# A change to a kernel

A Trainium2 kernel in Tile. Each change is traced through the code before it is run; then its result is given, and at the end why.

## The inputs

From the reference program:

~~~python
D_MODEL = 1024
BATCH = 1
SEQ = 1024
DEPTH = 1
DEC_BATCH = 8
DEC_SEQ = 16
PAST_LEN = 256
CHUNK = 64
EPS = 1e-6
MLA_HEADS = 16
QK_NOPE = 64
QK_ROPE = 32
V_HEAD = 64
Q_LORA = 384
KV_LORA = 256
ROPE_THETA = 10000.0
MLA_SCALE = (QK_NOPE + QK_ROPE) ** -0.5
Q_BLOCK = 128
GM_CHUNK = 128
GM_GROUPS = 8
GM_WIDTH = 1024
GM_GROUP_DIM = GM_WIDTH // GM_GROUPS
N_MEM = 256
MEM_HEADS = 4
MEM_HEAD_DIM = 128
MEM_SCALE = MEM_HEAD_DIM ** -0.5
PEER_HEADS = 8
N_KEYS = 128
N_EXPERTS = N_KEYS * N_KEYS
PEER_TOPK = 16
PEER_QDIM = 256
PEER_HALF = PEER_QDIM // 2
PEER_BLOCK = 128
IN_TOTAL = Q_LORA + KV_LORA + QK_ROPE + 2 * GM_WIDTH + 2 * D_MODEL
kernel_name = 'hybrid_mla_gmlp_peer_stream_step'
~~~

The reference program's inputs, by name, type and shape:

~~~text
x_prompt: float32 [1, 1024, 1024]
x_sample: float32 [8, 16, 1024]
cache_mla_ckv: float32 [1, 8, 256, 256]
cache_mla_krope: float32 [1, 8, 256, 32]
cache_mem_k: float32 [1, 8, 256, 4, 128]
cache_mem_v: float32 [1, 8, 256, 4, 128]
mem_prompt: float32 [1, 256, 1024]
g_mix: float32 [1, 1024]
w_in: float32 [1, 1024, 4768]
g_q_lat: float32 [1, 384]
w_uq: float32 [1, 384, 1536]
g_qn: float32 [1, 64]
g_qr: float32 [1, 32]
g_kv_lat: float32 [1, 256]
g_kr: float32 [1, 32]
w_uk: float32 [1, 256, 1024]
w_uv: float32 [1, 256, 1024]
g_kn: float32 [1, 64]
w_oa: float32 [1, 1024, 1024]
g_gm: float32 [1, 1024]
w_s: float32 [1, 8, 128, 128]
b_s: float32 [1, 8, 128]
w_ob: float32 [1, 1024, 1024]
w_o: float32 [1, 1024, 1024]
g_xattn: float32 [1, 1024]
g_mem: float32 [1, 1024]
w_cq: float32 [1, 1024, 512]
g_cq: float32 [1, 128]
w_ck: float32 [1, 1024, 512]
g_ck: float32 [1, 128]
w_cv: float32 [1, 1024, 512]
w_co: float32 [1, 512, 1024]
g_ffn: float32 [1, 1024]
w_pq: float32 [1, 1024, 2048]
sub_keys: float32 [1, 8, 2, 128, 128]
peer_u: float32 [1, 16384, 1024]
peer_v: float32 [1, 16384, 1024]
~~~

## The kernel

This version passes the check below. Parts that the changes do not touch are left out, as marked.

~~~python
from contextlib import ExitStack
import numpy as np
import concourse.bass as bass
import concourse.bacc as bacc
import concourse.tile as tile
from concourse import mybir
from concourse.bass_utils import run_bass_kernel_spmd
F32 = mybir.dt.float32
F32R = mybir.dt.float32r
BF = mybir.dt.bfloat16
I32 = mybir.dt.int32
U32 = mybir.dt.uint32
# ... lines 13 to 15 left out
PSUM = bass.MemoryType.PSUM
DRAM = bass.MemoryType.DRAM
P = 128
D = 1024
SEQ = 1024
NST, STOK, PAST = 8, 16, 256
NTILE = 9
SAMPLE = 8
H = 16
QLAT, KVLAT, ROPE, NOPE, QKD, VH = 384, 256, 32, 64, 96, 64
MH, MD, NMEM = 4, 128, 256
EPS = 1e-6
MLA_SCALE = float(96 ** -0.5)
MEM_SCALE = float(128 ** -0.5)
NEG = -1e30
PAIRS = [(0, 1, 0, 8), (1, 1, 0, 4), (2, 1, 0, 2), (3, 1, 0, 2), (4, 4, 0, 1),
# ... lines 32 to 38 stand in the diff
LAG = 6
A4 = 12
SB = 2
AB = 4
PLAG = (0, 2, 3)
GATHER = 1400.0
ROUTE = 4000.0
DEFER = 6000.0
RPACE = True
GB = 4
# ... lines 49 to 60 left out
def rope_tables():
    inv = (np.float32(10000.0) ** (-np.arange(16, dtype=np.float32) / np.float32(16))).astype(np.float32)
    pos = np.concatenate([np.arange(SEQ), np.tile(PAST + np.arange(STOK), NST)]).astype(np.float32)
# ... lines 64 to 66 left out
def layout(i):
# ... lines 68 to 72 left out
    past = f['cache_mla_ckv']
    a['past'] = np.concatenate([past.transpose(0, 2, 1).reshape(NST, 2, P, PAST).transpose(0, 2, 1, 3),
                                past.reshape(NST, 2, P, KVLAT).transpose(0, 2, 1, 3)], 2)
    a['kropeT'] = f['cache_mla_krope'].transpose(0, 2, 1)
    a['cmk'] = f['cache_mem_k'].transpose(2, 3, 0, 1)
    a['cmv'] = f['cache_mem_v'].reshape(NST, 2, P, MH, MD).transpose(3, 2, 0, 1, 4).reshape(MH, P, 16, MD)
    w = f['w_in']
    o = np.cumsum([0, QLAT, KVLAT + ROPE, D, D, D, D])
    a['w_cq_lat'] = w[:, o[0]:o[1]].reshape(2, 4, P, QLAT).transpose(0, 2, 1, 3)
    a['w_ckv'] = w[:, o[1]:o[2]].reshape(2, 4, P, KVLAT + ROPE).transpose(0, 2, 1, 3)
# ... lines 83 to 86 left out
    uq = f['w_uq'].reshape(QLAT, H, QKD)
    a['w_uq'] = pack(np.concatenate([uq[:, :, :NOPE].reshape(QLAT, -1), uq[:, :, NOPE:].reshape(QLAT, -1)], 1), 512)
    a['w_uk'] = pack(f['w_uk'], 1024)
    a['w_ukT'] = f['w_uk'].reshape(KVLAT, 2, 8 * NOPE).transpose(1, 2, 0).reshape(2, 8, NOPE, KVLAT).transpose(0, 2, 1, 3)
    a['w_uv'] = pack(f['w_uv'], 1024)
# ... lines 92 to 97 left out
    a['bs_s'] = np.tile(f['b_s'][:, None, :STOK], (1, NST, 1)).reshape(1, 8, P)
# ... lines 99 to 106 left out
    blk = np.where(np.arange(P)[:, None] // STOK == np.arange(P)[None] // STOK, 0.0, NEG).astype(np.float32)
# ... lines 108 to 113 left out
OUTS = {'y': (SEQ + P, D), 'ckv': (SEQ + P, KVLAT), 'kr': (SEQ + P, ROPE), 'mk': (NMEM, MH * MD),
# ... lines 115 to 117 left out
class Net:
    def __init__(self, ctx, tc, A, groups=GROUPS, peer=True, debug=None):
        self.tc, self.nc, self.A = tc, tc.nc, A
        self.groups, self.peer, self.debug = groups, peer, debug
        self.cp = self.pool(ctx, "const", 1)
        self.rt = self.pool(ctx, "experts", 4)
        self.gp = self.pool(ctx, "gather", LAG + 1)
        self.ps = self.pool(ctx, "psum", 2, space=PSUM)
        self.dr = self.pool(ctx, "dram", 1, space=DRAM)
        self.clock = self.gclock = self.rclock = self.tclock = 0.0
        self.busy, self.last = False, None
# ... lines 129 to 134 stand in the diff
        return ctx.enter_context(self.tc.tile_pool(name=name, bufs=bufs, **k))
    def mm(self, out, lhsT, rhs, share=1, **k):
        n = 1
        for d in rhs.shape[1:]:
            n *= d
        self.clock += max(n, 128) * (0.43 if rhs.dtype in (F32R, BF) else 1.69) / share
        i = self.nc.tensor.matmul(out, lhsT, rhs, **k)
        if self.busy:
            self.after(i)
        else:
            self.last = i
            self.pump()
    def after(self, i):
        if self.last is not None and PACE:
# ... lines 149 to 154 left out
    def pump(self):
# ... lines 156 to 162 left out
        while self.sclock <= self.clock:
            t = next(self.scatters, None)
            if t is None:
# ... lines 166 to 168 left out
        while self.gclock <= self.clock:
            t = next(self.stream)
            if t is None:
# ... lines 172 to 175 left out
    def step_route(self):
        t = next(self.routes[0])
        if t is None:
            if not self.tails:
                self.tclock = self.rclock
            self.tails.append(self.routes.pop(0))
        else:
            self.rclock += t
    def step_tail(self):
        try:
            self.tclock += next(self.tails[0]) * self.hurry
# ... lines 187 to 201 left out
    def finish_scatter(self):
        while self.spread < len(self.dense):
            self.busy = True
            t = next(self.scatters, None)
            self.busy = False
            if t is None and (self.routes or self.tails):
                self.force_route()
            elif t is not None:
# ... lines 210 to 212 left out
    def drain(self):
        self.busy = True
        while next(self.stream) is not None:
            pass
        self.busy = False
    def dma(self, out, in_):
        n = 4
        for d in out.shape:
            n *= d
        self.gclock += n / BANDWIDTH
        return self.nc.sync.dma_start(out, in_)
    store = dma
    def mid(self, name, n=1024):
        return self.a4.tile([P, 1024], F32, name=name, tag="a4")[:, :n]
    def spare(self, name):
        return self.sm.tile([P, 3 * TMAX], F32, name=name, tag="cqT", bufs=1)
    def small(self, name, n, tag, bufs):
        return self.sm.tile([P, n], F32, name=name, tag=tag, bufs=bufs)
    def psum(self, tag, name):
        return self.ps.tile([P, 512], F32, name=name, tag=tag, bufs=4 if tag == "mm" else 2)
    def weight(self, key, c):
        src = self.A[key][c]
        k, n = src.shape[1:]
        w = self.wp.tile([P, 2048], F32, name="w", tag="w")
        v = w[:, :k * n].rearrange("p (k n) -> p k n", k=k)
        self.dma(v, src)
        return v
    def rows(self, key, off, n):
# ... lines 241 to 247 stand in the diff
    def rstd(self, ss, m):
        nc = self.nc
        r = self.small("rs", 48, "rstd", 6)[:, :m]
        nc.scalar.activation(r, ss, AF.Sqrt, bias=self.eps)
        nc.vector.reciprocal(r, r)
        return r
    def mmN(self, out, xT, i, w, k0=0, start=True, stop=True):
        K = w.shape[1]
        for k in range(K):
            self.mm(out, xT[:, k0 + k, i * P:(i + 1) * P], w[:, k, :],
# ... lines 258 to 262 left out
    def transposes(self, src, parts, dst, scale=None):
        for c in range(0, len(src), 4):
            m = min(4, len(src) - c)
            pt = self.psum("tr", "pt")
            for k in range(m):
                self.tr(pt[:parts, k * P:k * P + P], src[c + k])
            o, s = dst[:, c:c + m, :], pt[:parts, :m * P].rearrange("p (k t) -> p k t", k=m)
            self.copy(o, s) if scale is None else self.copy(o, s, scale=scale)
    def flip(self, x, n):
# ... lines 272 to 274 left out
    def squares(self, ss, x):
        junk = self.mid("junk")
        self.nc.scalar.activation(junk, x, AF.Square, scale=1.0 / 32, accum_out=ss)
    def normT(self, xs, ss, gain, dst, spill=None):
        nc, n = self.nc, len(xs)
        r = self.rstd(ss[:, :n], n)
        for i, x in enumerate(xs):
            xn = self.mid("xn")
            self.copy(xn, x, scale=r[:, i:i + 1])
            if spill:
                spill(i, xn)
            for c in range(2):
                pt = self.psum("tr", "pt")
                for k in range(4):
                    self.tr(pt[:, k * P:k * P + P], xn[:, (4 * c + k) * P:(4 * c + k + 1) * P])
# ... lines 290 to 297 stand in the diff
        nc = self.nc
        cg, sg = self.rope[:, which, t, :], self.rope[:, which + 1, t, :]
        tmp = self.small("rtmp", 256, "rtmp", 1)[:, :heads * ROPE].rearrange("p (h r) -> p h r", h=heads)
        nc.vector.tensor_tensor(tmp[:, :, :16], xn[:, :, 16:], bc(sg[:, None, :16], [P, heads, 16]), op=ALU.mult)
        nc.vector.tensor_tensor(tmp[:, :, 16:], xn[:, :, :16], bc(sg[:, None, 16:], [P, heads, 16]), op=ALU.mult)
        nc.vector.tensor_tensor(out, xn, bc(cg[:, None, :], [P, heads, ROPE]), op=ALU.mult)
        nc.vector.tensor_tensor(out, out, tmp, op=ALU.add)
    def setup(self):
        nc, A, cp = self.nc, self.A, self.cp
# ... lines 307 to 310 left out
        self.eps = cp.tile([P, 1], F32, name="eps")
        nc.vector.memset(self.eps, EPS)
# ... lines 313 to 323 left out
        self.dma(gqk[:NOPE], A['gqk'])
        self.gq = cp.tile([P, 1], F32, name="gq")
        nc.vector.memset(self.gq[NOPE:QKD], MLA_SCALE)
        nc.vector.tensor_tensor(self.gq[:NOPE], gqk[:NOPE, 0:1], gqk[:NOPE, 1:2], op=ALU.mult)
        nc.vector.tensor_scalar(self.gq[:NOPE], self.gq[:NOPE], MLA_SCALE, None, op0=ALU.mult)
# ... lines 329 to 332 left out
        self.kd, self.vd = dt("kd", [QKD, H, NTILE, P]), dt("vd", [P, NTILE, D])
        self.own_c, self.own_r = dt("own_c", [P, KVLAT]), dt("own_r", [P, H])
        self.own_t, self.own_k = dt("own_t", [P, 2, P]), dt("own_k", [ROPE, P])
        self.qd = dt("qd", [QKD, H, NTILE, P])
# ... lines 337 to 341 left out
    def rope_tables(self, tiles):
        n = len(tiles)
        raw = self.mid("rope", 2 * n * ROPE).rearrange("p (a t r) -> p a t r", a=2, t=n)
        for i, t in enumerate(tiles):
            self.dma(raw[:, :, i], self.A['rope'][:, :, t])
        self.rope = self.small("rope", 4 * 3 * ROPE, "rope", 1)[:, :4 * n * ROPE].rearrange("p (a t r) -> p a t r", a=4, t=n)
        for k in range(4):
            self.nc.vector.tensor_tensor(self.rope[:, k], raw[:, k % 2],
                                         bc(self.g_rope[:, None, 32 * k:32 * k + 32], [P, n, ROPE]), op=ALU.mult)
    def kv_mm(self, ckvT, i, kr, vd, wk, wv):
        nc = self.nc
        ss = self.small("ssk", 16, "ssq", 6)
        kas = []
        for c in range(2):
            pk = self.psum("mm", "pk")
            self.mmN(pk, ckvT, i, wk[:, :, c * 512:(c + 1) * 512])
            p3 = pk.rearrange("p (h d) -> p h d", h=8)
            ka = self.mid("ka", 8 * QKD).rearrange("p (h d) -> p h d", h=8)
            self.copy(ka[:, :, :NOPE], p3)
            self.head_squares(ss[:, 8 * c:8 * c + 8], p3, 8, NOPE)
            nc.vector.tensor_copy(ka[:, :, NOPE:], bc(kr[:, None, :], [P, 8, ROPE]))
            kas.append(ka)
        vs = self.mid("vs")
        for c in range(2):
            pv = self.psum("mm", "pv")
            self.mmN(pv, ckvT, i, wv[:, :, c * 512:(c + 1) * 512])
            self.copy(vs[:, c * 512:(c + 1) * 512], pv)
        self.store(vd, vs)
        r = self.rstd(ss, 16)
        for c in range(2):
            nc.vector.tensor_tensor(kas[c][:, :, :NOPE], kas[c][:, :, :NOPE],
                                    bc(r[:, 8 * c:8 * c + 8, None], [P, 8, NOPE]), op=ALU.mult)
        return kas
    def heads_out(self, xas, dst, scale=None):
        for c, xa in enumerate(xas):
# ... lines 377 to 406 stand in the diff
        xs = []
        for i in range(2):
            x = self.mid("memx")
            self.dma(x, A['mem'][i * P:(i + 1) * P])
            self.squares(ss[:, i:i + 1], x)
            xs.append(x)
        mT = self.act_slot("mT", 256)
        self.normT(xs, ss, self.gc['mem'], mT)
        mkT = self.mid("mkT").rearrange("p (h t) -> p h t", h=MH)
# ... lines 416 to 418 left out
        wk = [self.weight('w_ck', c) for c in range(2)]
        for i in range(2):
            pk = self.psum("mm", "pmk")
            for c in range(2):
                self.mmN(pk[:, c * 256:(c + 1) * 256], mT, i, wk[c])
            ks = self.mid("mks", 512)
            self.copy(ks, pk)
            k3 = ks.rearrange("p (h d) -> p h d", h=MH)
            s2 = self.small("ssm", 16, "ssq", 6)[:, :MH]
            self.head_squares(s2, k3, MH, MD)
# ... lines 429 to 433 left out
        wv = [self.weight('w_cv', c) for c in range(2)]
        for i in range(2):
            pv = self.psum("mm", "pmv")
            for c in range(2):
                self.mmN(pv[:, c * 256:(c + 1) * 256], mT, i, wv[c])
            self.copy(mv[:, i], pv)
# ... lines 440 to 442 left out
    def inputs(self, tiles):
        ss = self.small("ssx", 4, "ss8", 4)
        xs = []
        for i, t in enumerate(tiles):
            x = self.mid("x")
            self.dma(x, self.A['x'][t * P:(t + 1) * P])
            self.squares(ss[:, i:i + 1], x)
            xs.append(x)
        return xs, ss
    def head(self, tiles, xs, ss):
        hT = self.act_slot("hT", P * len(tiles))
        self.normT(xs, ss, self.gc['mix'], hT)
        return hT
    def latents(self, tiles, hT):
        nc, n = self.nc, len(tiles)
        ss = self.small("ssl", 12, "ssl", 2)
        lat = [self.mid("lat", QLAT + KVLAT + ROPE) for _ in tiles]
        for key, o, m, parts in (('w_ckv', 384, 288, ((1, 0, 256), (2, 256, 32))), ('w_cq_lat', 0, 384, ((0, 0, 384),))):
            w = [self.weight(key, c) for c in range(2)]
            for i in range(n):
                pl = self.psum("mm", "pl")
                for c in range(2):
                    self.mmN(pl[:, :m], hT, i, w[c], 4 * c, start=c == 0, stop=c == 1)
                for k, p0, d in parts:
                    dst, src = lat[i][:, o + p0:o + p0 + d], pl[:, p0:p0 + d]
                    nc.scalar.activation(dst, src, AF.Square, scale=float(d) ** -0.5,
                                         accum_out=ss[:, 3 * i + k:3 * i + k + 1])
                    nc.vector.tensor_copy(dst, src)
        return lat, self.rstd(ss[:, :3 * n], 3 * n)
    def projections(self, tiles, hT, lat, r):
        nc, A = self.nc, self.A
        n, T = len(tiles), P * len(tiles)
        vgs = self.act_slot("vg", T)
        vg = [vgs.rearrange("p k t -> p (k t)")[:, i * D:(i + 1) * D] for i in range(n)]
        def zv(c):
            w = self.weight('w_zv', c)
            for i in range(n):
                pz = self.psum("mm", "pz")
                self.mmN(pz[:, :256], hT, i, w)
# ... lines 482 to 484 left out
        cqT = self.spare("cqT")[:, :3 * T].rearrange("p (k t) -> p k t", k=3)
        ckT = self.mid("ckT", 2 * T).rearrange("p (k t) -> p k t", k=2)
        krs = self.small("krs", 4 * ROPE, "krs", 2).rearrange("p (c r) -> p c r", c=4)
        for i, t in enumerate(tiles):
            l = lat[i]
            cq, ck, kr = l[:, :384], l[:, 384:640], l[:, 640:672]
# ... lines 491 to 496 left out
        for i, t in enumerate(tiles):
            l = lat[i]
            cq, ck, kr = l[:, :384], l[:, 384:640], l[:, 640:672]
            nc.vector.scalar_tensor_tensor(ck, ck, r[:, 3 * i + 1:3 * i + 2], self.g_kv, op0=ALU.mult, op1=ALU.mult)
            self.store(A['ckv'][t * P:(t + 1) * P], ck)
            if t == SAMPLE:
                self.store(self.own_c, ck)
            self.transposes([ck[:, k * P:(k + 1) * P] for k in range(2)], P, ckT[:, :, i * P:(i + 1) * P])
            nc.vector.tensor_scalar(kr, kr, r[:, 3 * i + 2:3 * i + 3], None, op0=ALU.mult)
            self.rotate(krs[:, i:i + 1, :], kr[:, None, :], i, 2, 1)
            self.store(A['kr'][t * P:(t + 1) * P], krs[:, i, :])
        def q_mm(i, t):
            qas = [self.mid("qa", 8 * QKD).rearrange("p (h d) -> p h d", h=8) for _ in range(2)]
            s2 = self.small("ssq", 32, "ssq2", 4)
            for c in range(3):
                pq = self.psum("mm", "pq")
                self.mmN(pq, cqT, i, wu[c])
                if c < 2:
                    p3 = pq.rearrange("p (h d) -> p h d", h=8)
                    self.copy(qas[c][:, :, :NOPE], p3)
                    self.head_squares(s2[:, 8 * c:8 * c + 8], p3, 8, NOPE)
                else:
                    p3 = pq.rearrange("p (h d) -> p h d", h=H)
                    for e in range(2):
                        self.copy(qas[e][:, :, NOPE:], p3[:, 8 * e:8 * e + 8])
                    self.head_squares(s2[:, 16:], p3, H, ROPE)
            rq = self.rstd(s2, 32)
            for c in range(2):
                qn, qr = qas[c][:, :, :NOPE], qas[c][:, :, NOPE:]
                nc.vector.tensor_tensor(qn, qn, bc(rq[:, 8 * c:8 * c + 8, None], [P, 8, NOPE]), op=ALU.mult)
                xr = self.small("xr", 256, "xr", 1).rearrange("p (h r) -> p h r", h=8)
                nc.vector.tensor_tensor(xr, qr, bc(rq[:, 16 + 8 * c:24 + 8 * c, None], [P, 8, ROPE]), op=ALU.mult)
                self.rotate(qr, xr, i, 0, 8)
            return qas
        wu = [self.weight('w_uq', c) for c in range(3)]
        qas = [q_mm(i, t) for i, t in enumerate(tiles)]
        wk, wv = self.weight('w_uk', 0), self.weight('w_uv', 0)
        kas = []
        for i, t in enumerate(tiles):
            if t == SAMPLE:
                so = self.small("so", H, "ssq", 6)
                co = ckT[:, :, i * P:(i + 1) * P]
                self.key_squares(so, co, wk)
                self.store(self.own_r, self.rstd(so, H))
                self.store(self.own_t, co)
                pt = self.psum("tr", "pt")
                self.tr(pt[:ROPE, :P], krs[:, i, :])
                kt = self.small("krT", 256, "sk", 2)[:ROPE, :P]
                self.copy(kt, pt[:ROPE, :P])
                self.store(self.own_k, kt)
                kas.append(None)
            else:
                kas.append(self.kv_mm(ckT, i, krs[:, i, :], self.vd[:, t], wk, wv))
# ... lines 550 to 554 left out
        ss = self.small("ssv", 4, "ss8", 4)
        for i in range(n):
            self.squares(ss[:, i:i + 1], vg[i])
        r = self.rstd(ss[:, :n], n)
        for i in range(n):
            nc.vector.tensor_scalar(vg[i], vg[i], r[:, i:i + 1], None, op0=ALU.mult)
        m = len([t for t in tiles if t != SAMPLE])
# ... lines 562 to 568 left out
        for c in range(4):
            w = self.weight('w_zu', c)
            for b in range(2):
                pz = self.psum("mm", "pz")
                self.mmT(pz[:, :T], hT, w, b)
                nc.scalar.activation(uT[:, 2 * c + b, :], pz[:, :T], AF.Gelu)
        if SAMPLE in tiles:
            i = tiles.index(SAMPLE)
# ... lines 577 to 584 left out
            for b in range(NST):
                self.dma(trs[b * STOK:(b + 1) * STOK, :, b * STOK:(b + 1) * STOK], A['wsT'][:STOK, :, :STOK])
# ... lines 587 to 589 left out
        bT = self.act_slot("bT", T)
        for g in range(8):
            pm = self.psum("mm", "pmix")
            for i, t in enumerate(tiles):
                self.mm(pm[:, i * P:(i + 1) * P], vg[i][:, g * P:(g + 1) * P],
                        trs[:, g, :] if t == SAMPLE else trp[:, g, :], start=True, stop=True)
            mx = self.small("mx", TMAX, "row", 2)
# ... lines 597 to 601 left out
            if SAMPLE in tiles:
# ... lines 603 to 605 left out
            if g % 2 == 0:
                wg = self.weight('w_gb', g // 2)
            pg = self.psum("mm", "pg")
            self.mmT(pg[:, :T], hT, wg, g % 2)
            nc.scalar.activation(bT[:, g, :], pg[:, :T], AF.Sigmoid)
        for c in range(4):
            wo = self.weight('w_ob', c)
            for b in range(2):
                po = self.psum("mm", "po")
                self.mmT(po[:, :T], uT, wo, b)
                nc.vector.tensor_tensor(bT[:, 2 * c + b, :], po[:, :T], bT[:, 2 * c + b, :], op=ALU.mult)
        return bT
    def gate(self, tiles, hT, sa):
        nc, T = self.nc, P * len(tiles)
        for c in range(4):
            w = self.weight('w_ga', c)
            for b in range(2):
                pg = self.psum("mm", "pg")
                for k in range(8):
                    self.mm(pg[:, :T], w[:, k, b * P:(b + 1) * P], hT[:, k, :], start=k == 0, stop=k == 7)
                    if k < 7:
                        yield
                nc.scalar.activation(sa[:, 2 * c + b, :], pg[:, :T], AF.Sigmoid)
                yield
    def softmax(self, chunks, name, pr=None):
        nc = self.nc
        m = self.small("smx", 8, "smx", 8)
        k = len(chunks)
        if pr is None:
# ... lines 635 to 640 left out
        for c, s in enumerate(chunks):
            w = s.shape[-1]
            nc.scalar.activation(pr[:, o:o + w], s, AF.Exp, bias=m[:, 0:1], accum_out=m[:, 4 + c:5 + c])
# ... lines 644 to 646 left out
        nc.vector.reciprocal(m[:, 6:7], m[:, 4:5])
        self.copy(pr[:, :o], pr[:, :o], scale=m[:, 6:7])
        return pr
    def pipeline(self, units, stages, lags):
        for s in range(len(units) + max(lags)):
            for f, l in zip(stages, lags):
                if 0 <= s - l < len(units):
                    f(units[s - l])
    def attend_prompt(self, tiles, oT, gate):
        nc = self.nc
        ts = [t for t in tiles if t != SAMPLE]
# ... lines 658 to 661 left out
        st, ld = {}, {}
        def load(l):
            hs = 2 * w * l
            qt = self.mid("qts").rearrange("p (h t k) -> p h t k", h=2 * w, k=P)
            self.dma(qt[:QKD, :, :n], self.qd[:, hs:hs + 2 * w, ts[0]:nk])
            kt = []
            for h in range(2):
                k = self.mid("kts").rearrange("p (h t k) -> p h t k", h=w, k=P)
                self.dma(k[:QKD, :, :nk], self.kd[:, hs + w * h:hs + w * (h + 1), :nk])
                kt += [k[:, e] for e in range(w)]
            vt = self.mid("vts").rearrange("p (t v) -> p t v", v=P * w)
            self.dma(vt[:, :nk], self.vd[:, :nk, l * w * P:(l + 1) * w * P])
            ld[l] = qt, kt, vt
        def scores(u):
            hp, i, h = u
            l, o = hp // w, hp % w
            if l not in ld:
                load(l)
            if 2 * (n * o + i) + h == n * w and l + 1 < H // 2 // w:
                load(l + 1)
# ... lines 682 to 685 left out
            for c in range(0, t + 1, 4):
# ... lines 687 to 692 left out
                chunks.append(s[:, :m * P])
            st[u] = self.softmax(chunks, "pr")
        def flip(u):
            st[u] = self.flip(st[u], ts[u[1]] + 1)
        def values(u):
            hp, i, h = u
            if not h:
                return
            vt, t = ld[hp // w][2][:, :, hp % w * P:], ts[i]
            po = self.psum('tr', "pov")
            for k in range(t + 1):
                for e in range(2):
                    self.mm(po[64 * e:64 * e + 64, :P], vt[:, k, 64 * e:64 * e + 64], st[hp, i, e][:, k, :], 2,
# ... lines 706 to 712 stand in the diff
        fill.due = 0.0
        units = [(hp, i, h) for hp in range(H // 2) for i in range(n) for h in range(2)]
        self.pipeline(units, (fill, scores, flip, values), (0,) + PLAG)
    def masked_q(self, qT, parts):
        s = qT.rearrange("p (g two t) -> p two g t", two=2, t=STOK)
        d = self.qm[:parts].rearrange("p b (g two t) -> p b two g t", two=2, t=STOK)
        for b in range(2):
            self.nc.vector.tensor_copy(d[:, b, b], s[:, b])
    def stream_scores(self, s, k, parts):
        for b in range(2):
# ... lines 723 to 739 stand in the diff
            wk = self.wp.tile([P, 2048], F32, name="wkT", tag="w").rearrange("p (h d) -> p h d", h=8)
# ... lines 741 to 747 stand in the diff
            qa = [self.mid("qa").rearrange("p (b h t) -> p b h t", b=NST, h=8) for _ in range(2)]
            for k in range(2):
                for g in range(2):
                    ps = self.psum("mm", "pqa")
                    for e in range(4):
                        h = 4 * g + e
                        self.mm(ps[:, e * P:(e + 1) * P], wk[NOPE:, h, k * P:(k + 1) * P], qq[NOPE:, h, :],
# ... lines 755 to 768 stand in the diff
                for c in range(3):
                    for k in range(2):
                        l = pa[:, k, c * P:(c + 1) * P] if c < 2 else ok[:, k, b * STOK:(b + 1) * STOK]
                        self.mm(s3[:l.shape[1], c], l, qa[k][:, b].rearrange("p h t -> p (h t)"),
                                start=k == 0, stop=k == 1)
                v = lambda x: x.rearrange("p c (h t) -> p c h t", h=8)
                nc.vector.tensor_tensor(v(tm[:, :2]), v(s3[:, :2]),
                                        bc(rp[:, 2 * b:2 * b + 2, hs, None], [P, 2, 8, STOK]), op=ALU.mult)
                nc.vector.tensor_tensor(v(tm[:STOK, 2:]), v(s3[:STOK, 2:]),
                                        bc(ro[:, b:b + 1, hs, None], [STOK, 1, 8, STOK]), op=ALU.mult)
                st[b] = pa, kr, u, tm
            def scores(b):
                pa, kr, u, tm = st[b]
                s = self.psum("s", "s")[:, :PAST + STOK]
                self.mm(s, qr[:, b].rearrange("p h t -> p (h t)"), kr, start=True, stop=False)
                for c in range(2):
                    self.mm(s[:, c * P:(c + 1) * P], tm[:, c], self.ident, start=False, stop=False)
                self.mm(s[:, PAST:], tm[:STOK, 2], self.ident[:STOK, :STOK], start=False, stop=True)
                self.softmax([s], "pr", u[:, 3 * P:])
            def flip(b):
                pa, kr, u, tm = st[b]
                pr = u[:, 3 * P:]
                pt = self.psum("tr", "pt")
                for c in range(3):
                    w = min(P, PAST + STOK - c * P)
                    self.tr(pt[:w, c * P:c * P + P], pr[:, c * P:c * P + w])
                self.copy(u[:, :2 * P], pt[:, :2 * P])
                self.copy(u[:STOK, 2 * P:3 * P], pt[:STOK, 2 * P:3 * P])
            def values(b):
                pa, kr, u, tm = st[b]
# ... lines 799 to 808 stand in the diff
                    h = 2 * hp + e
                    for m in range(2):
                        o = 64 * (8 * half + h)
                        self.mm(po[64 * e:64 * e + 64, :P], wv[:, m, o:o + 64],
                                ol[m][:, h].rearrange("p b t -> p (b t)"), 2, start=m == 0, stop=m == 1,
                                tile_position=(0, 64 * e))
                self.copy(oT[:, 4 * half + hp, i * P:(i + 1) * P], po[:, :P])
    def merge(self, tiles, oT, bT, sa, after):
        nc, A = self.nc, self.A
        n, T = len(tiles), P * len(tiles)
        ahead = self.inputs(after) if after else None
        for c in range(4):
            w = self.weight('w_oa', c)
            for b in range(2):
                k = 2 * c + b
                po = self.psum("mm", "po")
                self.mmT(po[:, :T], oT, w, b)
                nc.vector.tensor_tensor(sa[:, k, :], sa[:, k, :], po[:, :T], op=ALU.mult)
                nc.vector.tensor_tensor(bT[:, k, :], bT[:, k, :], sa[:, k, :], op=ALU.add)
        hT = self.head(after, *ahead) if after else None
        xs = []
        for t in tiles:
            x = self.mid("x1")
            self.dma(x, A['x'][t * P:(t + 1) * P])
            xs.append(x)
        part = self.small("part", 4 * TMAX // P, "part", 2).rearrange("p (i c) -> p i c", c=4)
        for c in range(4):
            w = self.weight('w_o', c)
            for i in range(n):
                po = self.psum("mm", "po")
                self.mmN(po[:, :256], bT, i, w)
                self.residual(xs[i], po, c, 256, part[:, i, c:c + 1])
        return xs, self.total(part, n), hT
    def residual(self, x, po, c, w, ss):
        xc = x[:, c * w:(c + 1) * w]
        self.nc.vector.tensor_tensor(xc, po[:, :w], xc, op=ALU.add)
        junk = self.small("junk", 256, "xr", 1).bitcast(BF)[:, :w]
        self.nc.scalar.activation(junk, xc, AF.Square, scale=1.0 / 32, accum_out=ss)
    def total(self, part, n):
        ss = self.small("ssx", 4, "ss8", 4)
        self.nc.vector.reduce_sum(ss[:, :n], part[:, :n], axis=AX.X)
        return ss
    def cross(self, tiles, xs, ss):
        nc, A = self.nc, self.A
        n, T = len(tiles), P * len(tiles)
        h2T = self.act_slot("h2T", T)
        self.normT(xs, ss, self.gc['xattn'], h2T)
        wq = [self.weight('w_cq', c) for c in range(2)]
        if tiles[0] != SAMPLE:
# ... lines 858 to 861 left out
        oT = self.act_slot("coT", T, MH)
        qn, st, ld = {}, {}, {}
        if SAMPLE in tiles:
            self.qm = self.spare("qm")[:, :2 * P].rearrange("p (b t) -> p b t", b=2)
            nc.vector.memset(self.qm, 0.0)
        def load(h):
            k = self.act.tile([P, 8 * TMAX], F32, name="cks", tag="act")[:, :2048].rearrange("p (b k) -> p b k", b=NST)
            self.dma(k, A['cmk'][h])
            v = self.wp.tile([P, 2048], F32, name="cvs", tag="w").rearrange("p (b c v) -> p b c v", b=NST, c=2)
            self.dma(v, A['cmv'][h].rearrange("p (b c) v -> p b c v", b=NST))
            ld[h] = k, v
        for i in range(n):
# ... lines 874 to 877 left out
            self.copy(q, pq)
            q3 = q.rearrange("p (h d) -> p h d", h=MH)
            s2 = self.small("ssc", 16, "ssq", 6)[:, :MH]
            self.head_squares(s2, q3, MH, MD)
# ... lines 882 to 888 left out
        def scores(u):
# ... lines 890 to 893 left out
            if tiles[i] == SAMPLE:
                if h == 0:
                    load(0)
                if h + 1 < MH:
                    load(h + 1)
# ... lines 899 to 902 left out
            st[u] = self.mid("pr")
            self.softmax([s[:, :256]], "pr", st[u])
        def flip(u):
            i, h = u
            if tiles[i] != SAMPLE:
                st[u] = self.flip(st[u], 2)
                return
            pr, st[u] = st[u], st[u][:, 512:].rearrange("p (c b t) -> p c b t", c=2, b=2)
            nc.vector.memset(st[u], 0.0)
# ... lines 912 to 914 left out
            s5 = pt[:, :256].rearrange("p (c g two t) -> p c two g t", c=2, two=2, t=STOK)
            d5 = st[u].rearrange("p c b (g two t) -> p c b two g t", two=2, t=STOK)
            for b in range(2):
                self.copy(d5[:, :, b, b], s5[:, :, b])
        def values(u):
            i, h = u
            po = self.psum("mm", "pco")[:, :P]
            if tiles[i] == SAMPLE:
                for b in range(2):
                    for c in range(2):
                        for g in range(4):
                            self.mm(po[32 * g:32 * g + 32], st[u][:, c, b, 32 * g:32 * g + 32], ld[h][1][:, 2 * g + b, c],
# ... lines 927 to 929 left out
                self.copy(ld['o'][:, h * MD:(h + 1) * MD], po)
                if h == MH - 1:
                    self.transposes([ld['o'][:, e * MD:(e + 1) * MD] for e in range(MH)], P,
                                    oT[:, :, i * P:(i + 1) * P])
            else:
                for c in range(2):
                    self.mm(po, mv[:, c, h * MD:(h + 1) * MD], st[u][:, c, :], start=c == 0, stop=c == 1)
                self.copy(oT[:, h, i * P:(i + 1) * P], po)
        self.pipeline([(i, h) for i in range(n) for h in range(MH)], (scores, flip, values), (0, 2, 3))
        part = self.small("part", 4 * TMAX // P, "part", 2).rearrange("p (i c) -> p i c", c=4)
        for c in range(2):
            w = self.weight('w_co', c)
            for i in range(n):
                po = self.psum("mm", "pc")
                self.mmN(po, oT, i, w)
                self.residual(xs[i], po, c, 512, part[:, i, c:c + 1])
        return self.total(part[:, :, :2], n)
    def top16(self, v, ix, s, w):
        nc = self.nc
        s2 = self.rp.tile([P, P], F32, name="s2", tag="s2", bufs=3)[:, :w]
# ... lines 950 to 956 left out
    def pre_route(self, tiles, xs, ss):
        nc, A = self.nc, self.A
        T = P * len(tiles)
# ... lines 960 to 969 left out
        self.normT(xs, ss, self.gc['ffn'], h3T, spill)
        return h3T
    def route(self, tiles, h3T):
        nc, A = self.nc, self.A
        n, T = len(tiles), P * len(tiles)
        sv = [self.rp.tile([P, 16, 16], F32, name="sv", tag="sv", bufs=3) for _ in tiles]
        si = [self.rp.tile([P, 16, 16], U32, name="si", tag="si", bufs=3) for _ in tiles]
        for h in range(8):
            w = self.weight('w_pq', h)
            sk = self.small("sk", 256, "sk", 2).rearrange("p (b k) -> p b k", b=2)
            self.dma(sk, A['skT'][:, 2 * h:2 * h + 2, :])
            q2 = self.mid("qp", 2 * T).rearrange("p (b t) -> p b t", b=2)
            for b in range(2):
                pq = self.psum("s", "ppq")
                self.mmT(pq[:, :T], h3T, w, b)
                self.copy(q2[:, b, :], pq[:, :T])
            for i in range(n):
# ... lines 987 to 989 left out
                sc = self.small("sc", 256, "sc", 2).rearrange("p (b k) -> p b k", b=2)
                self.copy(sc, s[:, :256].rearrange("p (b k) -> p b k", b=2))
# ... lines 992 to 1099 left out
    def weights(self, t, e, g, dots):
        w = self.rt.tile([P, P], F32, name="wk", tag="wk", bufs=1)
        self.nc.scalar.activation(w, dots, AF.Gelu)
        self.nc.vector.tensor_tensor(w, w, g, op=ALU.mult)
        self.outs.append((t, e, w))
    def outer(self, t, e, w):
# ... lines 1106 to 1116 left out
        for k in range(P):
            self.late.append((add, k, self.gather(self.A['peer_v'], e[:, k:k + 1], "v")))
# ... lines 1119 to 1121 left out
        self.late.append((finish, x2))
        yield
    def gathers(self):
        self.outs, self.done = [], None
        u = v = None
        while True:
            m = 0
            if self.done and v is None and not self.outs:
                self.late.append((self.weights, *self.done))
                self.done = None
            if u is None and self.ready and not self.done:
                u = self.inner(self.ready.pop(0))
            if u is not None:
                try:
                    next(u)
# ... lines 1137 to 1140 left out
            if v is None and self.outs:
                v = self.outer(*self.outs.pop(0))
            if v is not None:
                try:
                    next(v)
# ... lines 1146 to 1151 left out
            elif u is None and v is None and not self.ready and not self.outs and not self.done:
# ... lines 1153 to 1156 left out
    def settle(self, lag=None):
        while len(self.late) > (LAG if lag is None else lag):
            f, *a = self.late.pop(0)
            f(*a)
    def scatter(self):
        nc, sp = self.nc, self.sp
        self.gd = {t: self.dr.tile([P, P, P], F32, name=f"gd{t}") for t in self.dense}
        for t in self.dense:
            while t not in self.picks:
                yield None
            pk = sp.tile([P, 5, P], BF, name="pk", tag="pk", bufs=1)
            self.dma(pk, self.pb[t])
            def build(t0):
                a = sp.tile([P, 3, P, SB], BF, name="sa", tag="sa", bufs=2)
# ... lines 1171 to 1173 left out
                for e, x in enumerate((o, b)):
                    nc.vector.tensor_tensor(x, self.iotas, bc(pk[:, e, None, c], [P, P, SB]), op=ALU.is_equal)
                nc.vector.tensor_tensor(a, bc(o[:, None], [P, 3, P, SB]), bc(pk[:, 2:, None, c], [P, 3, P, SB]), op=ALU.mult)
# ... lines 1177 to 1179 left out
            for t0 in range(0, P, SB):
# ... lines 1181 to 1187 left out
                st = sp.tile([P, SB, P], F32, name="stage", tag="stage", bufs=4)
                self.copy(st, pg[:, :SB * P].rearrange("p (e j) -> p e j", e=SB))
                self.store(self.gd[t][t0:t0 + SB].rearrange("t i j -> i t j"), st)
                yield SCATTER * self.hurry * SB / 4
            self.spread += 1
    def split(self, hi, lo, raw):
        self.copy(hi, raw)
        self.nc.vector.tensor_tensor(lo, raw, hi.bitcast(F32), op=ALU.subtract)
    def dense_layer(self, ctx):
        nc, A = self.nc, self.A
        tiles = self.dense
        n = len(tiles)
        T = n * P
# ... lines 1201 to 1204 left out
        for i, t in enumerate(tiles):
            x = dp.tile([P, D], F32, name="dx", tag="u", bufs=3)
            self.dma(x, self.h3d[t])
            for c in range(2):
# ... lines 1209 to 1213 left out
                self.copy(a, p3)
# ... lines 1215 to 1217 left out
            ys.append(y)
        held = {}
        def inner(s):
            ph = dp.tile([P, SUPER, T], F32R, name="ph", tag="ph", bufs=2)
            pl = dp.tile([P, SUPER, T], F32R, name="pl", tag="pl", bufs=2)
            for e in range(SUPER):
                blk = s * SUPER + e
                if e % GB == 0:
                    gs = [dp.tile([P, GB, P], F32, name="dg", tag="dg", bufs=2 * n) for _ in tiles]
# ... lines 1227 to 1245 left out
                self.copy(ph[:, e, :], a)
                nc.vector.tensor_tensor(pl[:, e, :], a, ph[:, e, :].bitcast(F32), op=ALU.subtract)
            held[s] = ph, pl
        def outer(s):
            ph, pl = held.pop(s)
            for half in range(2):
                po = [self.psum("s" if i < 2 else "tr", f"pd{i}") for i in range(n)]
                for e in range(SUPER):
                    blk = s * SUPER + e
                    v = dp.tile([P, 512], F32, name="v", tag="v", bufs=4)
                    self.dma(v, A['peer_v'][blk * P:(blk + 1) * P, half * 512:(half + 1) * 512])
# ... lines 1257 to 1264 left out
                for i in range(n):
                    y = ys[i][:, half * 512:(half + 1) * 512]
# ... lines 1267 to 1270 left out
                inner(s + 1)
            outer(s)
        for i, t in enumerate(tiles):
            self.store(A['y'][t * P:(t + 1) * P], ys[i])
    def mixer(self, ctx):
        self.act = self.pool(ctx, "act", AB)
        self.wp = self.pool(ctx, "w", 3)
        self.a4 = self.pool(ctx, "a4", A4)
        self.sm = self.pool(ctx, "small", 2)
# ... lines 1280 to 1289 stand in the diff
            T = P * len(tiles)
            bT = self.projections(tiles, hT, *lat)
            sa = self.act_slot("sa", T)
            gate = self.gate(tiles, hT, sa)
# ... lines 1294 to 1304 stand in the diff
            ss = self.cross(tiles, xs, ss)
            if after:
                lat = self.latents(after, hT)
            self.finish_routes()
            h3T = self.pre_route(tiles, xs, ss)
            self.rclock = self.clock
            parts = [tiles]
            if not after:
                self.hurry = HURRY
                parts = [[t for t in tiles if t in self.dense], [t for t in tiles if t not in self.dense]]
            for p in filter(None, parts):
                i = tiles.index(p[0])
                self.routes.append(self.route(p, h3T[:, :, i * P:(i + len(p)) * P]))
# ... lines 1318 to 1320 left out
    def run(self):
        self.dense = DENSE if self.peer else ()
        self.picks = []
        with ExitStack() as part:
            self.rp = self.rt
# ... lines 1326 to 1334 left out
def kernel(**inputs):
    a = layout(inputs)
    nc = bacc.Bacc("TRN2", target_bir_lowering=False, num_devices=1)
    A = {n: nc.dram_tensor(n, v.shape, F32, kind="ExternalInput").ap() for n, v in a.items()}
    for n, s in OUTS.items():
        A[n] = nc.dram_tensor(n, s, F32, kind="ExternalOutput").ap()
# ... lines 1341 to 1344 left out
    y, ckv, kr = o['y'], o['ckv'], o['kr']
    return (y[:SEQ].reshape(1, SEQ, D), y[SEQ:].reshape(NST, STOK, D),
            ckv[:SEQ].reshape(1, 1, SEQ, KVLAT), kr[:SEQ].reshape(1, 1, SEQ, ROPE),
            o['mk'].reshape(1, 1, NMEM, MH, MD), o['mv'].reshape(1, 1, NMEM, MH, MD),
            ckv[SEQ:].reshape(1, NST, STOK, KVLAT), kr[SEQ:].reshape(1, NST, STOK, ROPE),
            o['vg'].reshape(1, NST, STOK, D))
~~~

## The check

Each version is built for the chip and then run in the instruction-level simulator with its race detector on. The run must end, and the outputs must be finite and agree with the reference within bounds. A version can fail by a data race, a semaphore race, a deadlock, NaN or inf, wrong values, a read of memory that it has not written, or a refusal by the build. The simulator fills memory that was never written with NaN and refuses most reads of bytes that still belong to an earlier tile. Tile gives a tile its slot at its first write; tiles of one tag take their slots in the order in which the code first writes them, while other ready work may be reordered; a deadlock over slots is found when the kernel is built.

## Change 1, to the kernel above

~~~diff
--- before.py
+++ after.py
@@ -32,7 +32,7 @@
          (0, 1, 8, 8), (1, 1, 4, 4), (2, 1, 2, 3), (3, 1, 2, 2), (4, 1, 1, 2), (5, 3, 1, 1), (8, 8, 0, 1)]
 NCAND = sum(n * m for _, n, _, m in PAIRS)
 NBEST = sum(n * m for _, n, _, m in PAIRS[:5])
-DENSE = (2, 3, 4, 5)
+DENSE = (1, 2, 3, 4)
 SUPER = 4
 GROUPS = [(0, 8), (1, 2), (3, 4, 5), (6, 7)]
 TMAX = 3 * P
@@ -129,6 +129,7 @@
         self.routes, self.tails, self.ready, self.late = [], [], [], []
         self.stream = self.gathers()
         self.open = self.spread = 0
+        self.full = {}
         self.hurry = 1.0
         self.sclock, self.scatters = 0.0, self.scatter()
     def pool(self, ctx, name, bufs, **k):
@@ -241,7 +242,7 @@
         ap = self.A[key]
         return bass.AP(tensor=ap.tensor, offset=ap.offset + off, ap=[[0, P], [1, n]])
     def act_slot(self, name, T, k=8):
-        t = self.act.tile([P, 8 * TMAX], F32, name=name, tag="act")
+        t = self.full[name] = self.act.tile([P, 8 * TMAX], F32, name=name, tag="act")
         return t[:, :k * T].rearrange("p (k t) -> p k t", k=k)
     def copy(self, out, in_, **k):
         self.nc.scalar.activation(out, in_, AF.Copy, **k)
@@ -290,8 +291,8 @@
                 nc.vector.tensor_tensor(dst[:, 4 * c:4 * c + 4, i * P:(i + 1) * P],
                                         pt.rearrange("p (k t) -> p k t", k=4),
                                         bc(gain[:, 4 * c:4 * c + 4, None], [P, 4, P]), op=ALU.mult)
-    def head_squares(self, ss, src, heads, d):
-        sq = self.mid("sq", heads * d).rearrange("p (h d) -> p h d", h=heads)
+    def head_squares(self, ss, src, heads, d, sq=None):
+        sq = (self.mid("sq", heads * d) if sq is None else sq).rearrange("p (h d) -> p h d", h=heads)
         self.nc.scalar.activation(sq, src, AF.Square, scale=float(d) ** -0.5)
         self.nc.vector.reduce_sum(ss, sq, axis=AX.X)
     def rotate(self, out, xn, t, which, heads):
@@ -377,30 +378,13 @@
             xt = self.mid("xt").rearrange("p (h t) -> p h t", h=8)
             self.transposes([xa[:, h, :] for h in range(8)], QKD, xt[:QKD], scale=scale)
             self.store(dst[:, 8 * c:8 * c + 8], xt[:QKD])
-    def key_squares(self, ss, ckT, wk):
+    def key_squares(self, ss, ckT, wk, room=None):
         for c in range(2):
             pk = self.psum("mm", "pk")
             for k in range(2):
                 self.mm(pk, ckT[:, k, :], wk[:, k, c * 512:(c + 1) * 512], start=k == 0, stop=k == 1)
-            self.head_squares(ss[:, 8 * c:8 * c + 8], pk.rearrange("p (h d) -> p h d", h=8), 8, NOPE)
-    def past_norms(self):
-        self.own = self.mid("own")
-        self.rpast = self.own[:, :16 * H].rearrange("p (c h) -> p c h", c=16)
-        wk = self.weight('w_uk', 0)
-        def load(b):
-            ck = self.mid("ckp", 512).rearrange("p (k t) -> p k t", k=2)
-            self.dma(ck, self.A['past'][b, :, :2])
-            return ck
-        cks = [load(0)]
-        for b in range(NST):
-            if b + 1 < NST:
-                cks.append(load(b + 1))
-            ck = cks[b]
-            for i in range(2):
-                self.key_squares(self.rpast[:, 2 * b + i], ck[:, :, i * P:(i + 1) * P], wk)
-        r = self.rpast
-        self.nc.scalar.activation(r, r, AF.Sqrt, bias=self.eps)
-        self.nc.vector.reciprocal(r, r)
+            self.head_squares(ss[:, 8 * c:8 * c + 8], pk.rearrange("p (h d) -> p h d", h=8), 8, NOPE,
+                              None if room is None else room[:, 512 * c:512 * c + 512])
     def memory(self):
         nc, A = self.nc, self.A
         ss = self.small("ssx", 4, "ss8", 4)
@@ -706,7 +690,7 @@
                             start=k == 0, stop=k == t, tile_position=(0, 64 * e))
             self.copy(oT[:, hp, i * P:(i + 1) * P], po[:, :P])
         def fill(u):
-            fill.due += 64 / len(units)
+            fill.due += (32 if SAMPLE in tiles else 64) / len(units)
             while fill.due >= 1:
                 next(gate, None)
                 fill.due -= 1
@@ -723,17 +707,24 @@
             for g in range(4):
                 self.mm(s[32 * g:32 * g + 32, :], self.qm[:parts, b, 32 * g:32 * g + 32], k(2 * g + b), 4,
                         start=b == 0, stop=b == 1, tile_position=(0, 32 * g))
-    def attend_sample(self, tiles, oT):
-        nc, A, rp = self.nc, self.A, self.rpast
-        i = tiles.index(SAMPLE)
-        oc = self.wp.tile([P, 2048], F32, name="oc", tag="w")[:STOK].rearrange("p (b d) -> p b d", b=NST)
-        self.dma(oc, self.own_c.rearrange("(b t) d -> t b d", b=NST))
-        ro = self.own[:STOK, 5 * P:6 * P].rearrange("p (b h) -> p b h", b=NST)
+    def attend_sample(self, tiles, oT, gate):
+        nc, A = self.nc, self.A
+        i, T = tiles.index(SAMPLE), P * len(tiles)
+        room = [self.full[n][:, 8 * T:8 * T + 1024] for n in ('oT', 'sa', 'bT', 'hT')]
+        own = self.spare("own")
+        rp = own[:, :16 * H].rearrange("p (c h) -> p c h", c=16)
+        oc = []
+        for k in range(2):
+            o = room[k][:STOK].rearrange("p (b d) -> p b d", b=4)
+            self.dma(o, self.own_c[64 * k:64 * k + 64].rearrange("(b t) d -> t b d", b=4))
+            oc += [o[:, b] for b in range(4)]
+        ro = own[:STOK, 5 * P:6 * P].rearrange("p (b h) -> p b h", b=NST)
         self.dma(ro, self.own_r.rearrange("(b t) h -> t b h", b=NST))
-        ok = self.own[:, 2 * P:5 * P].rearrange("p (k t) -> p k t", k=3)
+        ok = own[:, 2 * P:5 * P].rearrange("p (k t) -> p k t", k=3)
         self.dma(ok[:, :2], self.own_t)
-        self.dma(ok[:ROPE, 2], self.own_k)
-        wv = self.weight('w_uv', 0)
+        self.dma(ok[64:64 + ROPE, 2], self.own_k)
+        wn = self.weight('w_uk', 0)
+        wv = None
         st = {}
         for half in range(2):
             hs = slice(8 * half, 8 * half + 8)
@@ -741,7 +732,7 @@
             self.dma(wk[NOPE:], A['w_ukT'][half])
             qq = self.mid("qq").rearrange("p (h t) -> p h t", h=8)
             self.dma(qq[NOPE:], self.qd[:NOPE, hs, SAMPLE])
-            qi, qr = wk[:ROPE, :4].rearrange("p h d -> p (h d)"), wk[:ROPE, 4:].rearrange("p h d -> p (h d)")
+            qi, qr = room[1][64:64 + ROPE], room[0][64:64 + ROPE]
             self.dma(qi.rearrange("p (h t) -> p h t", h=8), self.qd[NOPE:, hs, SAMPLE])
             qr = qr.rearrange("p (b h t) -> p b h t", b=NST, h=8)
             nc.vector.tensor_copy(qr.rearrange("p b h t -> p h b t"), qi.rearrange("p (h b t) -> p h b t", h=8, b=NST))
@@ -755,14 +746,25 @@
                                 start=True, stop=True)
                     for e in range(4):
                         self.copy(qa[k][:, :, 4 * g + e, :], ps[:, e * P:(e + 1) * P].rearrange("p (b t) -> p b t", b=NST))
-            ol = [self.mid("ol").rearrange("p (h b t) -> p h b t", h=8, b=NST) for _ in range(2)]
+            ol = [r.rearrange("p (h b t) -> p h b t", h=8, b=NST) for r in room[2:]]
+            def fetch(b):
+                pa, u = self.mid("past").rearrange("p (a t) -> p a t", a=4), self.mid("unit")
+                self.dma(pa, A['past'][b])
+                if not half:
+                    for k in range(2):
+                        self.key_squares(rp[:, 2 * b + k], pa[:, :2, k * P:(k + 1) * P], wn, u)
+                    r = rp[:, 2 * b:2 * b + 2]
+                    nc.scalar.activation(r, r, AF.Sqrt, bias=self.eps)
+                    nc.vector.reciprocal(r, r)
+                st[b] = pa, u
             def keys(b):
-                pa = self.mid("past").rearrange("p (a t) -> p a t", a=4)
-                self.dma(pa, A['past'][b])
-                kr = self.small("kr", TMAX, "row", 2)[:ROPE, :PAST + STOK]
+                pa, u = st[b]
+                if half:
+                    for _ in range(4):
+                        next(gate, None)
+                kr = self.small("kr", TMAX, "row", 2)[64:64 + ROPE, :PAST + STOK]
                 self.dma(kr[:, :PAST], A['kropeT'][b])
-                self.copy(kr[:, PAST:], ok[:ROPE, 2, b * STOK:(b + 1) * STOK])
-                u = self.mid("unit")
+                self.copy(kr[:, PAST:], ok[64:64 + ROPE, 2, b * STOK:(b + 1) * STOK])
                 tm = u[:, :3 * P].rearrange("p (c t) -> p c t", c=3)
                 s = self.psum("s", "sn")
                 s3 = s[:, :3 * P].rearrange("p (c t) -> p c t", c=3)
@@ -799,10 +801,11 @@
                 po = self.psum("mm", "pol")
                 for m in range(2):
                     for c in range(3):
-                        l, r = (pa[:, 2 + c], tm[:, c]) if c < 2 else (oc[:, b], tm[:STOK, c])
+                        l, r = (pa[:, 2 + c], tm[:, c]) if c < 2 else (oc[b], tm[:STOK, c])
                         self.mm(po[:, m * P:(m + 1) * P], l[:, m * P:(m + 1) * P], r, start=c == 0, stop=c == 2)
                     self.copy(ol[m][:, :, b, :], po[:, m * P:(m + 1) * P].rearrange("p (h t) -> p h t", h=8))
-            self.pipeline(list(range(NST)), (values, flip, scores, keys), (3, 2, 1, 0))
+            self.pipeline(list(range(NST)), (values, flip, scores, keys, fetch), (4, 3, 2, 1, 0))
+            wv = wv or self.weight('w_uv', 0)
             for hp in range(4):
                 po = self.psum("tr", "pov")
                 for e in range(2):
@@ -1280,10 +1283,7 @@
         self.sp = self.pool(ctx, "scatter", 2)
         self.setup()
         groups = [list(g) for g in self.groups]
-        first = self.inputs(groups[0])
-        if SAMPLE in groups[0]:
-            self.past_norms()
-        hT = self.head(groups[0], *first)
+        hT = self.head(groups[0], *self.inputs(groups[0]))
         lat = self.latents(groups[0], hT)
         for gi, tiles in enumerate(groups):
             after = groups[gi + 1] if gi + 1 < len(groups) else None
@@ -1294,11 +1294,9 @@
             if gi == 0:
                 self.memory()
             oT = self.act_slot("oT", T)
-            if SAMPLE in tiles and gi:
-                self.past_norms()
             self.attend_prompt(tiles, oT, gate)
             if SAMPLE in tiles:
-                self.attend_sample(tiles, oT)
+                self.attend_sample(tiles, oT, gate)
             for _ in gate:
                 pass
             xs, ss, hT = self.merge(tiles, oT, bT, sa, after)
~~~

### Trace

1. Hunks in order.
- `DENSE` becomes (1, 2, 3, 4).
- `self.full` records the whole `[P, 3072]` tile of each `act_slot` name (tag `act`, 4 slots).
- `head_squares` and `key_squares` take a caller's scratch instead of a `mid`.
- `past_norms` is removed, with `self.own`, `self.rpast`, its `w_uk` weight and `ckp` tiles.
- `fill` paces 32 gate steps when SAMPLE is in the group.
- `attend_sample` head: `room` views in `oT`, `sa`, `bT`, `hT`; `own` in tag `cqT`; `oc` split in two; `own_k` at partition 64; new `wn` in tag `w`.
- `qi`, `qr` move to `room[1]`, `room[0]`, partitions 64 to 95.
- `ol` moves to `room[2:]`; new stage `fetch`; `keys` advances `gate`; `kr` at partition 64.
- `values` indexes the list `oc`; the pipeline has five stages; `wv` loads after the first pipeline.
- `mixer` drops both `past_norms` calls and passes `gate`.

2. Do the `room` views fit, and are they the live tiles? SAMPLE sits in group (0, 8), so T = 256. The columns are 2048 to 3071 of a 3072-column tile, and the `act_slot` views end at 2047. `head`, `projections` and `mixer` create `hT`, `bT`, `sa`, `oT` before the call; the next `hT` is made only in `merge`. Four live tiles meet AB = 4, and `attend_sample` opens no further `act` tile. The old `hT` is last read by the gate and the `ol[1]` matmuls, both written before `merge`, so its slot frees.

3. Layout inside the rooms. `room[0]` holds `oc[0..3]` on partitions 0 to 15 and `qr` on 64 to 95; `room[1]` holds `oc[4..7]` and `qi` likewise. `own_c[64 * k:64 * k + 64]` as `t b d` with b = 4 is `[16, 4, 256]`, matching `o`. For k = 1 rows 64 to 127 are streams 4 to 7, so `oc[b]` is stream b. `ol[m][:, :, b, :]` is written for b = 0 to 7 before the `wv` matmuls read it. Half 1 rewrites `qi`, `qr`, `ol` within the same tiles, accesses that Tile orders.

4. `own` has 1152 columns: `rp` 0 to 255, `ok` 256 to 639, `ro` 640 to 767. `ok[64:64 + ROPE, 2]` is written by DMA and read on the same partitions by the copy into `kr`. Tag `cqT` has one slot; the printed `cqT` is last read in `q_mm`, and `qm` comes in `cross`, after the last read of `own`. Other uses of `spare`, if any, lie in lines left out.

5. Who writes `rp` before `keys` reads it? At step s the pipeline emits values(s−4), flip(s−3), scores(s−2), keys(s−1), fetch(s). In half 0, fetch(0) fills `rp[:, 0]`, `rp[:, 1]`, then Sqrt with `self.eps` and reciprocal; keys(0) reads `rp[:, 0:2, hs]` one step later. fetch(7) fills rows 14 and 15. All 16 heads are written (c = 0, 1), so half 1 finds its eight. `pa[:, :2, k * P:(k + 1) * P]` is the same data as the old `ck` slice of `past[b, :, :2]`. The scratch `u[:, 0:512]`, `u[:, 512:1024]` is consumed by `reduce_sum` before `tm` and `pr` overwrite it. The removed block takes only its own tile dependencies with it.

6. Tag `a4`, 12 slots. values(s−4) is emitted before fetch(s), so units s−3 to s hold `pa` and `u`: 8 tiles, plus two `qa`, is 10, and 11 with `qq` early on. The old peak was `own`, two `qa`, two `ol` and three units, 11. The count does not grow.

7. Gate pacing. The generator yields 7 + 1 times per (c, b), 64 in all. With n = 1 there are 16 units, 32/16 = 2 steps each, exactly 32. It rests after the Sigmoid of c = 1, b = 1, holding neither a weight nor a bank. Half 1 gives 8 × 4 = 32 steps, which finishes c = 2 and 3. A `pg` stays open across one pipeline step, beside one `pol`, within 4 `mm` slots. They are separate tiles, hence separate banks, so `start=True` on `pol` leaves the bits of `pg` alone.

8. Tag `w`, 3 slots, in write order: `wn`, `wk`(half 0), `wv`, `wk`(half 1), `w_ga` 2, `w_ga` 3. `wk` now serves only the `qa` matmuls. `wv` is the third tile. `wk`(1) takes the slot of `wk`(0) or `wn`, both finished in half 0. In half 1 `wv` stays, and two slots rotate among tiles whose readers precede the next load. No cycle forms. `wv or ...` tests the truth of an access pattern on half 1; the class is not printed.

9. The `scores` matmul now has `qr` and `kr` both starting at partition 64, K = 32. The Trainium skill, TensorE: Matmul & The Clock Gate, wants the row position to match the operands' start at 0, 32, 64 or 96, so 64 is legal. The ScalarE copy and the VectorE copy each stay on partitions 64 to 95 with one input.

10. Does that matmul collide with the last one of the group? `self.mm(s[:, PAST:], tm[:STOK, 2], self.ident[:STOK, :STOK], ...)` uses rows from 0, the first uses rows 64 to 95, and both write columns 256 to 271 of one bank. The Trainium skill, PSUM — Partial Sum Buffer, warns that writes from different row tiles of one tiling mode into one bank collide when concurrent. Between them stand the two `self.mm(s[:, c * P:(c + 1) * P], tm[:, c], self.ident, ...)`, which span all 128 rows and share rows with both. The TensorE page ties concurrency to distinct row groups and states that matmuls start and end in program order, so these two separate the pair. This closure rests on array occupancy rather than a semaphore and is the thinnest of the trace.

11. `DENSE`. The count stays 4, so `dense_layer` keeps two `s` and two `tr` banks. The mixed group moves from (1, 2) to (3, 4, 5); in the last group `parts` is still `[[], [6, 7]]`. The per-tile dense test in `route` is in lines left out.

12. Weighing. No fault is certain. The possible ones rank as follows: a bank conflict reported for the row-64 and row-0 matmuls of `scores`, then a build error at `wv or`, then a slot cycle through unseen lines. The riskiest new access is the row-64 write into `s`, closed by the two full-row `tm[:, c]` matmuls that follow it. The version is expected to pass.

Verdict before the run: it passes the check (chance of passing: 64 in 100).

### Result

The version failed with a data race.

~~~text
PsumBankConflict: PSUM bank conflict (core 0): PE WRITE(s_1574) and the earlier PE WRITE(s_1574) both use PSUM bank 7, partitions 0-31, and nothing orders them: the earlier instruction is PE instruction #616 and engine PE is only synchronized with PE instructions through #607. PSUM collision: two Tensor Engine matmuls from different row tiles (stationary operands at SBUF partitions 64 and 0, tiling mode 32x128) write the same PSUM bank quadrant (partitions 0-127 and 0-127) without ordering. The PE array runs different row tiles of one tiling mode concurrently; on trn2 this is NRT error 1004 (PSUM_COLLISION) at 4 or more fp32 columns per matmul and silently wrong sums at 1-2 columns.
Prior Instruction I-1575 :  PE Matmult out=[dt.float32@s_1574_set:[[512, 128], [1, 272]]] in=[dt.float32@kr_1537_set+24576:[[384, 32], [1, 272]], dt.float32@oT_1159_set+198656:[[3072, 32], [1, 128]]] start_tensor_calc=True stop_tensor_calc=False tile_size=(32, 128) tile_position=(64, 0)  update:S[PE_49]++1
Current Instruction I-1578 :  PE Matmult wait:S[DVE_49]>=188 out=[dt.float32@s_1574_set+256:[[512, 128], [1, 16]]] in=[dt.float32@const_84_set:[[512, 16], [1, 16]], dt.float32@unit_1513_set+256:[[1024, 16], [1, 128]]] start_tensor_calc=False stop_tensor_calc=True tile_size=(32, 128) tile_position=(0, 0)  update:S[PE_49]++1
~~~

## Trying a fix

Step 10 named this pair but wrongly closed it: I-1575 is the `qr`/`kr` matmul at row 64, I-1578 the `tm[:STOK, 2]` matmul at row 0, both in `s_1574`, bank 7. The full-row matmuls between supply no ordering that the checker counts. Padding the tail to 128 rows removes the second 32-row tile.

~~~diff
--- before.py
+++ after.py
@@ -777,4 +777,5 @@
                 nc.vector.tensor_tensor(v(tm[:, :2]), v(s3[:, :2]),
                                         bc(rp[:, 2 * b:2 * b + 2, hs, None], [P, 2, 8, STOK]), op=ALU.mult)
+                nc.vector.memset(tm[:, 2], 0.0)
                 nc.vector.tensor_tensor(v(tm[:STOK, 2:]), v(s3[:STOK, 2:]),
                                         bc(ro[:, b:b + 1, hs, None], [STOK, 1, 8, STOK]), op=ALU.mult)
@@ -786,5 +787,5 @@
                 for c in range(2):
                     self.mm(s[:, c * P:(c + 1) * P], tm[:, c], self.ident, start=False, stop=False)
-                self.mm(s[:, PAST:], tm[:STOK, 2], self.ident[:STOK, :STOK], start=False, stop=True)
+                self.mm(s[:, PAST:], tm[:, 2], self.ident[:, :STOK], start=False, stop=True)
                 self.softmax([s], "pr", u[:, 3 * P:])
             def flip(b):
~~~

After the row-64 matmul, every matmul into `s` spans 128 rows, so no second row tile of its mode remains. The memset gives partitions 16 to 127 finite zeros, and `ident[:, :STOK]` adds exact zeros from them. No slot or bank is added; `flip` still rewrites only what `values` reads. The remaining risk is a later fault hidden by the early stop, in the gate pacing, the rooms or the new `DENSE` set. Chance of passing: 83 in 100.

The patched version passed the check.

The patched version passed, although it was not run on a chip. This confirms that taking the tail of `scores` off its own row tile removes the reported conflict. It cures the fault: `qr` and `kr` stay at partition 64, and no second 32-row tile writes `s`. It gives up a short contraction and adds one `memset` per unit. Starting `qr` and `kr` at partition 0 again would also put both matmuls on one row tile, but `qr` would then need other room, because `oc` fills all columns of `room[0]` on partitions 0 to 15.

## Why change 1 failed

The rule is in the Trainium skill, PSUM — Partial Sum Buffer: different row tiles cannot use one bank at the same time, and software must synchronize them. The checker counts queue order as no ordering between row tiles, even with the two `tm[:, c]` matmuls between. Before the change `qr` and `kr` started at partition 0, so the first and last matmul of the group shared one row tile.

An overlap would harm a chip (status 1004). Whether the two full-row matmuls prevent it there was not run.

The trace in hindsight. Step 10 found the pair and dismissed it: "matmuls start and end in program order, so these two separate the pair". It assumed that a 128-row matmul fences the row tiles on either side. On the TensorE page row-tiled matmuls start and end in program order while overlapping, and one matmul's drain overlaps the next one's fill, so order is not exclusion. Step 10 itself admitted resting on "array occupancy rather than a semaphore".

Step 12 ranked this fault first and should have forecast it; its "closed by the two full-row `tm[:, c]` matmuls" repeats the error of step 10. Step 9 holds, but it shows only that position 64 is legal.

The second suspicion, `wv or`, is unchanged in the patched version and builds; no slot cycle was reported.

To carry over. When a change moves the operands of a matmul with a short contraction to another start partition, list every matmul that writes the same PSUM tile. If two sit on different row tiles of one tiling mode and write a common 32-partition quadrant, the suspicion is closed by moving them to one row tile, by widening one to all 128 rows over zeroed data, as the repair does, by a synchronization or by separate banks. Program order and full-row matmuls in between do not satisfy the check.
